# A change to a kernel

A Trainium2 kernel in raw Bass. Each change is traced through the code before it is run; then its result is given, and at the end why.

## The inputs

From the reference program:

~~~python
D_MODEL = 2048
BATCH = 1
SEQ = 128
DEPTH = 1
DEC_BATCH = 1
DEC_SEQ = 256
PAST_LEN = 128
GRID_W = 64
D_MIX = D_MODEL
GLA_WIDTH = D_MIX // 2
GLA_HEADS = 4
GLA_DV = GLA_WIDTH // GLA_HEADS
GLA_DK = GLA_DV // 2
GLA_KDIM = GLA_HEADS * GLA_DK
GLA_RANK = 16
GLA_TAU = 16.0
GLA_CHUNK = 64
HY_WIDTH = D_MIX - GLA_WIDTH
HY_ORDER = 2
HY_SHORT = 3
HY_BANDS = 16
HY_PE_DIM = 1 + 2 * HY_BANDS
HY_FILTER_HIDDEN = 64
HY_TARGET = 1e-2
HY_FAST_PCT = 0.3
HY_SLOW_PCT = 1.5
N_GROUPS = 4
EXP_PER_GROUP = 4
N_EXPERTS = N_GROUPS * EXP_PER_GROUP
TOP_K_IN_GROUP = 2
D_EXPERT = D_MODEL // 4
N_IN_COLS = 2 * GLA_KDIM + 2 * GLA_WIDTH + 2 * GLA_RANK + (HY_ORDER + 1) * HY_WIDTH
EPS = 1e-6
kernel_name = 'hybrid_gla_hyena_hmoe_diffusion_step'
~~~

The reference program's inputs, by name, type and shape:

~~~text
x_prompt: float32 [1, 128, 2048]
x_sample: float32 [1, 256, 2048]
c: float32 [1, 2048]
state_gla_fwd: float32 [1, 1, 4, 128, 256]
state_gla_bwd: float32 [1, 1, 4, 128, 256]
c_ctx: float32 [2048]
w_ada: float32 [1, 2048, 12288]
b_ada: float32 [1, 12288]
g_pre_mix: float32 [1, 2048]
g_post_mix: float32 [1, 2048]
g_pre_ffn: float32 [1, 2048]
g_post_ffn: float32 [1, 2048]
w_in: float32 [1, 2048, 6176]
w_dec_f: float32 [1, 16, 512]
b_dec_f: float32 [1, 512]
w_dec_b: float32 [1, 16, 512]
b_dec_b: float32 [1, 512]
g_gla: float32 [1, 256]
hy_conv_w: float32 [1, 3, 3072]
hy_conv_b: float32 [1, 3072]
hy_w1: float32 [1, 33, 64]
hy_b1: float32 [1, 64]
hy_w2: float32 [1, 64, 64]
hy_b2: float32 [1, 64]
hy_w3: float32 [1, 64, 4096]
hy_freq: float32 [1, 64]
hy_bias: float32 [1, 2, 1024]
g_hy: float32 [1, 1024]
w_out: float32 [1, 2048, 2048]
w_router_grp: float32 [1, 2048, 4]
b_router_grp: float32 [1, 4]
w_router_exp: float32 [1, 2048, 16]
b_router_exp: float32 [1, 16]
w_exp_gate: float32 [1, 16, 2048, 512]
w_exp_up: float32 [1, 16, 2048, 512]
w_exp_down: float32 [1, 16, 512, 2048]
~~~

## The kernel

This version passes the check below. Parts that the changes do not touch are left out, as marked.

~~~python
import math
from contextlib import ExitStack
import numpy as np
import concourse.bass as bass
from concourse import mybir
F32 = mybir.dt.float32
I32 = mybir.dt.int32
ALU = mybir.AluOpType
ACT = mybir.ActivationFunctionType
AX = mybir.AxisListType
P = 128
D = 2048
KT = D // P
SEQ, DEC = 128, 256
NT = (SEQ + DEC) // P
TOK = NT * P
COND = [0, 1, 1]
# ... lines 18 to 22 left out
HALF = HYW // 2
BANDS, HID = 16, 64
PE_DIM = 1 + 2 * BANDS
NG, EPG = 4, 4
NE = NG * EPG
DE = 512
EPS = 1e-6
NCOL = 512
COL_Q, COL_K, COL_V, COL_G = 0, 512, 1024, 2048
COL_LR, COL_HY = 3072, 3104
SLOT = 4096
RING = 3
BLK = 64
MAXB = NE + (2 * TOK - 2) // BLK
# ... lines 37 to 46 left out
def shape_constants():
    ident = np.eye(P, dtype=np.float32)
    tri = np.triu(np.ones((P, P), np.float32), 1)
    sel = np.zeros((P, 2, P), np.float32)
# ... lines 51 to 53 left out
    total = np.zeros((P, 32), np.float32)
    for j in range(4):
        total[32 * j + np.arange(NG + NE), np.arange(NG + NE)] = 1
    rows = np.concatenate([np.arange(BLK) - BLK, BLK * np.arange(MAXB + 2), BLK * np.arange(TOK // BLK) + 0.5,
                           np.full(MAXB + 1, TOK / P)])
# ... lines 59 to 65 stand in the diff
    masks[:, 0] = same & (i[:, None] <= i[None, :])
    masks[:, 1] = same & (i[:, None] >= i[None, :])
# ... lines 68 to 83 left out
    return dict(k_base=base, k_masks=masks, k_dft=dft.astype(np.float32).reshape(P, -1), k_pe=pe, k_decay=decay)
N_ROWS = BLK + MAXB + 2 + TOK // BLK + MAXB + 1
# ... lines 86 to 88 left out
    def op(self, ins, sem=None):
        sem = self.step if sem is None else sem
        ins.then_inc(sem, 1)
        self.n[sem.name] = self.n.get(sem.name, 0) + 1
        self.last = (sem, self.n[sem.name])
    def sync(self):
        self.e.wait_ge(*self.last)
ARENA = 26624
MIX = 6144
AT_ARENA = RING * SLOT
# ... lines 99 to 104 left out
def build(nc, T):
    ctx = ExitStack()
    with ctx:
        def sb(name, shape, dt=F32):
            return ctx.enter_context(nc.sbuf_tensor("s_" + name, shape, dt))
        sems = {}
        def S(name):
            if name not in sems:
                sems[name] = ctx.enter_context(nc.semaphore(name))
            return sems[name]
        mem = sb("mem", [P, MEM])
        ring_mem = mem[:, 0:AT_ARENA]
        arena = mem[:, AT_ARENA:AT_HT]
# ... lines 118 to 130 stand in the diff
        decs = sb("decs", [P, 2, HEADS, NCH])
        wpair = sb("wpair", [P, 2, NT])
# ... lines 133 to 136 left out
        ident, tri = base[:, 0:P], base[:, P:2 * P]
        sel = base[:, 2 * P:4 * P].rearrange("p (c m) -> p c m", c=2)
        total = base[:, 4 * P:4 * P + 32]
        at_row = 4 * P + 32
        pos_row = base[:, at_row:at_row + BLK]
        blk_row = base[:, at_row + BLK:at_row + BLK + MAXB + 2]
        over_row = base[:, at_row + BLK + MAXB + 2:at_row + BLK + MAXB + 2 + TOK // BLK]
# ... lines 144 to 149 stand in the diff
            assert start + n <= ARENA, (start, n)
            v = arena[0:rows, start:start + n]
            if len(shape) == 1:
                return v
            names = "abcde"[:len(shape)]
            sizes = dict(zip(names, shape))
            return v.rearrange(f"p ({' '.join(names)}) -> p {' '.join(names)}", **sizes)
        x_sb = region(2 * MIX, NT, D)
        y_sb = region(3 * MIX, NT, D)
        h_tm = region(0, NT, D)
        w1s = region(24576, HID, rows=PE_DIM)
# ... lines 161 to 167 stand in the diff
        wlr = region(21504, KT, 2 * RANK)
        wdec = region(22016, 2, NCOL)
# ... lines 170 to 192 left out
        biasr = region(25600, HALF)
        def at(start, *shape, rows=P):
# ... lines 195 to 200 stand in the diff
        rT = hdn[:, :]
        def small(*shape):
# ... lines 203 to 236 left out
        y_dram = nc.dram_tensor("y_slots", [Y_ROWS + 1, D], F32).ap()
        gate_dram = nc.dram_tensor("gate_rows", [2, D], F32).ap()
        prompt_gate = nc.dram_tensor("prompt_gate", [1, D], F32).ap()
        x_rows = [T["x_prompt"][0], T["x_sample"][0, 0:P], T["x_sample"][0, P:2 * P]]
        out_rows = [T["y_prompt"][0], T["y_sample"][0, 0:P], T["y_sample"][0, P:2 * P]]
        uses, used = {}, {b: [] for b in range(8)}
# ... lines 243 to 245 left out
        def wait_read(eng, reader, key):
            eng.wait_ge(S(f"free_{reader}{uses[key][0]}"), nth_read(reader, key))
        def take(pe, bank, key, readers=("dve",)):
            assert key not in uses, key
            if used[bank]:
                for r in uses[used[bank][-1]][1]:
                    wait_read(pe, r, used[bank][-1])
            uses[key] = (bank, readers, len(used[bank]) + 1)
            used[bank].append(key)
        def filled(key):
            return S(f"full{uses[key][0]}")
        def read(eng, key):
            bank, _, nth = uses[key]
            eng.wait_ge(S(f"full{bank}"), nth)
            return bank
        def freed(reader, key):
            return S(f"free_{reader}{uses[key][0]}")
        loads, released = [], []
        def slot_view(slot):
# ... lines 265 to 271 stand in the diff
            return slot_view(slot).rearrange("p (k n) -> p k n", k=8)
        def slot_done(ins, key=None):
            if key is None:
                n = 1 + sum(s is S("ring_used") for s, _ in released)
                ins.then_inc(S("ring_used"), 1)
                released.append((S("ring_used"), n))
            else:
                ins.then_inc(filled(key), 1)
                released.append((filled(key), uses[key][2]))
        def w_block(w, row0, col0):
            return w[row0:row0 + 8 * P, col0:col0 + NCOL].rearrange("(k p) n -> p k n", p=P)
        w_ada, w_in, w_out = T["w_ada"][0], T["w_in"][0], T["w_out"][0]
# ... lines 284 to 297 stand in the diff
        def piece_src(n):
            q, a, b = chunk_place(n // PIECES)
            rows = n % PIECES * 2 * P
            cols = q * D + 2 * a * NCOL
            return w_ada[rows:rows + 2 * P, cols:cols + 2 * NCOL].rearrange("(k p) (j c) -> p k j c", p=P, c=NCOL)[
                :, :, :, b * 256:(b + 1) * 256]
# ... lines 304 to 310 stand in the diff
            return mem[:, at_:at_ + 2 * NCOL].rearrange("p (c n) -> p c n", c=2)
        def chunk_key(m):
# ... lines 313 to 316 left out
        @block.tensor
# ... lines 318 to 332 stand in the diff
                take(pe, bank, key)
                pe.wait_ge(S("chunk_ready"), m + 1)
                for c in range(2):
                    for j in range(2):
                        r = 32 * (2 * a + j)
                        mi = mm(ps[r:r + 32, bank, b * 256:(b + 1) * 256], one_col[:, c, :],
# ... lines 339 to 384 stand in the diff
                v = next_slot(pe, w_block(w, kh * 8 * P, col0))
                for m_ in range(n):
                    bk = f"{key}_{m_}"
                    if kh == 0:
                        take(pe, banks[m_], bk, readers)
                    if m_ == 2 and between:
# ... lines 391 to 398 stand in the diff
                        else:
                            m = mm(ps[:, banks[m_], :], hT[:, kk, m_ * P:(m_ + 1) * P], v[:, k, :],
                                   start=(kk == 0), stop=(kk == KT - 1))
                        if k == 7 and (m_ < n - 1 or kh == 0):
                            if kh == 1:
                                m.then_inc(filled(bk), 1)
# ... lines 405 to 411 left out
                if (key, kh) in ADA_SUMS:
                    ada_sum(ADA_SUMS[key, kh])
# ... lines 414 to 420 stand in the diff
                j = k % 4
                m = mm(ps[32 * j:32 * j + 32, 4, 0:TOK], wlr[:, k, :], hT[:, k, :], start=(k < 4), stop=(k >= KT - 4),
                       skip_group_check=True)
            m.then_inc(filled("lr"), 1)
            wait_read(pe, "act", "lr")
            pe.wait_ge(S("in_dec"), 128)
            for d in range(2):
                for h in range(HEADS):
                    take(pe, 4 + h % 2, f"la{d}{h}", ("act", "dve"))
                    mm(ps[:, 4 + h % 2, 0:TOK], wdec[:, d, h * DK:(h + 1) * DK], lrT,
                       start=True, stop=True).then_inc(filled(f"la{d}{h}"), 1)
# ... lines 432 to 434 left out
            for d in range(2):
                pe.wait_ge(S("ks_ready"), d + 1)
                for t in range(NT):
# ... lines 438 to 440 left out
                    m.then_inc(filled(f"ks{d}{t}"), 1)
# ... lines 442 to 478 left out
            def gla_head(h):
                yield from gla_updates(h)
                gla_scores(h, 0)
                yield
                for t in range(NT):
                    if t + 1 < NT:
                        gla_scores(h, t + 1)
                    gla_output(h, t)
                    yield
# ... lines 488 to 571 left out
            def turn_y(g, banks):
                pe.wait_ge(*((S("ygla_ready"), NT * HEADS), (S("yhy_ready"), NT))[g])
                for kt in range(8):
                    bank = banks[kt % 2]
                    take(pe, bank, f"yT{g}{kt}", ("act",))
                    for t in range(NT):
                        src = gtm[:, t, kt * P:(kt + 1) * P] if g == 0 else \
                            z2[:, t, kt // 4, (kt % 4) * P:(kt % 4 + 1) * P]
                        toks = slice(t * P, (t + 1) * P) if g == 0 or t == 0 else slice(SEQ + t - 1, TOK, 2)
                        m = tr(ps[:, bank, toks], src, ident)
                    m.then_inc(filled(f"yT{g}{kt}"), 1)
# ... lines 583 to 592 left out
            mod_columns(3, 6)
            out_half(0, 1)
# ... lines 595 to 601 stand in the diff
                for g in range(4):
# ... lines 603 to 606 left out
                    for i in range(4):
                        kt = 4 * g + i
                        m = tr(ps[:, bank, i * P:(i + 1) * P], h_tm[:, t, kt * P:(kt + 1) * P], ident)
                    m.then_inc(filled(key), 1)
            def route(t):
# ... lines 612 to 616 left out
                toks = slice(t * P, (t + 1) * P)
# ... lines 618 to 621 left out
                if t == NT - 1:
                    m.then_inc(filled("routerT"), 1)
# ... lines 624 to 792 left out
            stored_rows(ORDER[2], 4, range(4))
# ... lines 794 to 807 stand in the diff
                pieces[0] += 1
                if n < 4:
                    sp.wait_ge(*released[max(i for i in range(KT) if loads[i][0] == 2)])
                else:
                    sp.wait_ge(S("piece_used"), n - 3)
                v = piece_view(n).rearrange("p k (j c) -> p k j c", j=2)
                for j in range(2):
                    sp.dma_start(v[:, :, j, :], piece_src(n)[:, :, j, :]).then_inc(S(f"piece{n % 4}"), 16)
            for i, (slot, src) in enumerate(loads):
                before = [n for n in range(i) if loads[n][0] == slot]
                if before:
                    sp.wait_ge(*released[before[-1]])
                v = slot_view(slot)
                if len(src.shape) == 3:
# ... lines 822 to 829 stand in the diff
                if j < 4:
                    w = (wu, wg)[j % 2][e].rearrange("(p k) n -> p k n", k=KT)[:, 8 * (j // 2):8 * (j // 2) + 8, :]
# ... lines 832 to 834 left out
                sp.dma_start(weights(e, j), w).then_inc(S(f"w{i}"), 16)
            wait_read(sp, "dve", "c32")
            load_weights(0, 3)
            sp.wait_ge(S("piece_used"), CHUNKS * PIECES)
            load_weights(0, 2)
            for s in (1, 0):
                sp.wait_ge(*released[max(i for i in range(len(loads)) if loads[i][0] == s)])
                load_weights(0, s)
            sp.wait_ge(S("x2_ready"), NT)
            load_weights(0, 4)
            load_weights(1, 1)
            for t in range(NT):
                if t == NT - 1:
                    sp.wait_ge(filled("h223"), uses["h223"][2])
                    load_weights(1, 2)
                wait_read(sp, "act", f"h2{t}3")
                sp.dma_start(h_dram[t * P:(t + 1) * P, :], h_tm[:, t, :]).then_inc(S("h_stored"), 16)
# ... lines 852 to 864 left out
            for n, t in enumerate(ORDER[:2]):
                sp.wait_ge(S("out_ready"), n + 1)
                sp.dma_start(out_rows[t], yga[t][0]).then_inc(S("out_done"), 16)
            for half in range(2):
                c = slice(half * (D // 2), (half + 1) * (D // 2))
                sp.wait_ge(S("out_ready"), half + 3)
                sp.dma_start(out_rows[ORDER[2]][:, c], yga[ORDER[2]][0][:, c]).then_inc(S("out_done"), 16)
            sp.wait_ge(S("out_done"), 16 * (NT + 1))
        @block.gpsimd
        def _(pool):
# ... lines 875 to 887 left out
            g.op(nc.gpsimd.memset(reset[:, :].rearrange("p (c s) -> p c s", s=CHUNK)[:, :, 0:1], 0.0), S("pool_const"))
# ... lines 889 to 898 stand in the diff
                           ).then_inc(S("in_lr"), 16)
            pool.wait_ge(S("wdec_zero"), 1)
            for j in range(4):
                r = 32 * j
                pool.dma_start(wdec[r:r + RANK, 0, :], T["w_dec_f"][0]).then_inc(S("in_dec"), 16)
                pool.dma_start(wdec[r + RANK:r + 2 * RANK, 1, :], T["w_dec_b"][0]).then_inc(S("in_dec"), 16)
            pool.dma_start(masks[:, :, :], T["k_masks"]).then_inc(S("in_masks"), 16)
# ... lines 906 to 912 left out
            for h in range(HEADS):
# ... lines 914 to 917 left out
                for d, name in enumerate(("state_gla_fwd", "state_gla_bwd")):
                    pool.dma_start(Sst[:, d, 2, :], T[name][0, 0, h]).then_inc(S("in_s0"), 16)
                wait_read(pool, "dve", f"upd{h}11")
                for d, name in enumerate(("new_fwd", "new_bwd")):
                    pool.dma_start(T[name][0, 0, h], Sst[:, d, 1, :]).then_inc(S("state_out"), 16)
            for i in range(3):
                rows = slice((NE - 1) * BLK + i * DEC, (NE - 1) * BLK + (i + 1) * DEC)
                pool.dma_start(y_dram[rows, :], T["x_sample"][0]).then_inc(S("y_filled"), 16)
            pool.wait_ge(S("in_base"), 16)
# ... lines 927 to 930 left out
            pool.dma_start(decay, T["k_decay"][:, :, 0:HALF]).then_inc(S("in_decay"), 16)
            pool.dma_start(dft, T["k_dft"].rearrange("p (i m) -> p i m", m=P)).then_inc(S("in_dft"), 16)
            for hb in range(2):
                for o in range(2):
                    ho = 2 * hb + o
                    cols = slice(hb * HALF, (hb + 1) * HALF)
                    if ho > 0:
                        pool.wait_ge(S("taps_read"), ho)
                        load_w3(hb, o)
                        if ho == 2:
# ... lines 941 to 947 stand in the diff
            wait_read(pool, "dve", "c32")
            for t in range(NT):
                pool.dma_start(x_sb[:, t, :], x_rows[t]).then_inc(S("in_x_again"), 16)
            pool.wait_ge(S("gate_rows"), 32)
            wait_read(pool, "act", "yT17")
# ... lines 953 to 959 stand in the diff
            g.sync()
            wrg, wre = T["w_router_grp"][0], T["w_router_exp"][0]
            pool.dma_start(wr[:, :, 0:NG], wrg.rearrange("(k p) n -> p k n", p=P)).then_inc(S("in_router"), 16)
            pool.dma_start(wr[:, :, NG:NG + NE], wre.rearrange("(k p) n -> p k n", p=P)).then_inc(S("in_router"), 16)
            pool.dma_start(br[:, 0:NG], T["b_router_grp"].broadcast_to([P, NG])).then_inc(S("in_router"), 16)
            pool.dma_start(br[:, NG:NG + NE], T["b_router_exp"].broadcast_to([P, NE])).then_inc(S("in_router"), 16)
# ... lines 966 to 1004 left out
        def _(act):
            a = Engine(act, S("act_step"))
# ... lines 1007 to 1012 stand in the diff
            for dst, src in ((w1s, T["hy_w1"][0]), (w2s[:, 0:HID], T["hy_w2"][0]), (w2s[:, HID:2 * HID], T["hy_w2"][0]),
                             (pe_sb, T["k_pe"]), (fcol[0:HID, 0:1], T["hy_b1"].rearrange("a h -> h a")),
# ... lines 1015 to 1028 stand in the diff
            def roots(col, n, width):
                a.sync()
                s = stat[:, col:col + n]
                a.op(A(s, s, ACT.Sqrt, bias=stat[:, 62:63], scale=1.0 / width), S("rms"))
            act.wait_ge(S("in_x"), 16 * NT)
            for t in range(NT):
# ... lines 1035 to 1047 stand in the diff
                a.op(A(dst, ps[:, b, 0:n], func), freed("act", key))
            for m_ in range(4):
# ... lines 1050 to 1083 left out
            def conv_middle(hb, part, m_):
                key, c = f"hy{hb}{part}_{m_}", part * 8 + hb * 4 + m_
                b = read(act, key)
                a.op(A(hyT[:, m_, :], ps[:, b, 0:TOK], ACT.Identity, bias=colB[:, 72 + c:73 + c],
                       scale=colB[:, 24 + c:25 + c]), freed("act", key))
# ... lines 1089 to 1228 left out
            with act.Fori(0, stored) as b:
# ... lines 1230 to 1234 left out
                rows = y_dram[bass.ds(b * BLK, BLK), :].rearrange("r (a c n) -> r a c n", a=2, c=2)
# ... lines 1236 to 1263 left out
        def _(dve):
# ... lines 1265 to 1267 left out
            def inverse_roots(col, n):
                rms_n[0] += 1
                dve.wait_ge(S("rms"), rms_n[0])
                v.op(ve.reciprocal(stat[:, col:col + n], stat[:, col:col + n]))
# ... lines 1272 to 1278 stand in the diff
                b = read(dve, key)
                u, n = ftmp[0:n_rows, 0, :], ftmp[0:n_rows, 1, :]
                v.op(ve.tensor_scalar(u, ps[0:n_rows, b, 0:TOK], fcol[0:n_rows, bcol:bcol + 1], fcol[0:n_rows, 2:3],
                                      ALU.add, ALU.mult),
                     freed("dve", key))
                v.sync()
                v.op(ve.tensor_scalar(n, u, 1 / (2 * math.pi), MAGIC, ALU.mult, ALU.add))
                v.sync()
                v.op(ve.tensor_scalar(n, n, MAGIC, None, ALU.subtract))
                v.sync()
                v.op(ve.scalar_tensor_tensor(out=u, in0=n, scalar=-TWO_PI_HI, in1=u, op0=ALU.mult, op1=ALU.add))
                v.sync()
# ... lines 1291 to 1316 stand in the diff
                    v.op(ve.tensor_tensor(mod[:, q, :], mod[:, q, :], g, ALU.mult), S("mod_ready"))
            def ada_steps():
                for m in range(CHUNKS):
                    before = [i for i in range(m) if SUMS_AT[i] == SUMS_AT[m]]
                    if before:
                        bank, _, nth = uses[chunk_key(before[-1])]
                        dve.wait_ge(S(f"full{bank}"), nth)
                    for i in range(PIECES):
                        n = PIECES * m + i
                        dve.wait_ge(S(f"piece{n % 4}"), 32 * (n // 4 + 1))
                        for k in range(2):
                            for c in range(2):
                                w, scale, o = piece_view(n)[:, k, :], sT[:, 2 * i + k, c:c + 1], chunk_sums(m)[:, c, :]
# ... lines 1330 to 1341 left out
            ada = ada_steps()
# ... lines 1343 to 1369 stand in the diff
                    wait_read(dve, "act", f"la{d}{h}")
# ... lines 1371 to 1406 left out
            run(20)
# ... lines 1408 to 1414 stand in the diff
                        dve.wait_ge(S("state_out"), 32 * h)
                    if i == 2:
                        dve.wait_ge(S("in_s0"), 32 * (h + 1))
                    for d in range(2):
                        c, old, new = SCAN[d][i]
                        key = f"upd{h}{i}{d}"
                        upd, sem = ps[:, read(dve, key), 0:DV], freed("dve", key)
# ... lines 1422 to 1439 left out
            def meanwhile(h, event):
                if h == 2:
                    run(1)
# ... lines 1443 to 1449 stand in the diff
                meanwhile(h, 4)
                for t in range(NT):
                    if t + 1 < NT:
                        mask_scores(h, t + 1)
                    gate_output(h, t)
                    meanwhile(h, 5 + t)
# ... lines 1456 to 1550 left out
            dve.wait_ge(S("in_masks"), 16)
# ... lines 1552 to 1559 stand in the diff
            gla_head(3)
# ... lines 1561 to 1594 left out
            def h_columns2(t, groups=(1, 3)):
                for g in groups:
                    b = read(dve, f"h2T{t}{g}")
                    for i in range(4):
                        kt = 4 * g + i
# ... lines 1600 to 1816 left out
    T = {name: nc.dram_tensor("in_" + name, a.shape, mybir.dt.from_np(a.dtype), kind="ExternalInput").ap()
         for name, a in arrays.items()}
    for name, shape in _OUTS:
        T[name] = nc.dram_tensor("out_" + name, shape, F32, kind="ExternalOutput").ap()
# ... lines 1821 to 1823 left out
~~~

## The check

Each version is built for the chip and then run in the instruction-level simulator with its race detector on. The run must end, and the outputs must be finite and agree with the reference within bounds. A version can fail by a data race, a semaphore race, a deadlock, NaN or inf, wrong values, a read of memory that it has not written, or a refusal by the build. The simulator fills memory that was never written with NaN and refuses most reads of bytes that still belong to an earlier tile.

## Change 1, to the kernel above

~~~diff
--- before.py
+++ after.py
@@ -59,7 +59,11 @@
     rows[BLK + MAXB + 2] = -0.5
     tokens = np.arange(P)[:, None] + P * np.arange(NT)[None, :] - TOK
     lower = (np.arange(P) >= BLK)[:, None]
-    base = np.concatenate([ident, tri, sel.reshape(P, 2 * P), total, np.tile(rows, (P, 1)), tokens, lower], 1).astype(np.float32)
+    conds = np.zeros((P, 32), np.float32)
+    for j in range(4):
+        for c in range(2):
+            conds[32 * j + c, c] = 1
+    base = np.concatenate([ident, tri, sel.reshape(P, 2 * P), total, np.tile(rows, (P, 1)), tokens, lower, conds], 1).astype(np.float32)
     masks = np.zeros((P, 2, P), np.int32)
     i = np.arange(P)
     same = (i[:, None] // CHUNK) == (i[None, :] // CHUNK)
@@ -118,13 +122,13 @@
         hT = mem[:, AT_HT:AT_MOD].rearrange("p (k t) -> p k t", k=KT)
         mod = mem[:, AT_MOD:AT_GAIN].rearrange("p (q n) -> p q n", q=6)
         gain = mem[:, AT_GAIN:MEM].rearrange("p (q n) -> p q n", q=4)
-        base = sb("base", [P, 4 * P + 32 + N_ROWS + NT + 1])
+        base = sb("base", [P, 4 * P + 32 + N_ROWS + NT + 1 + 32])
         masks = sb("masks", [P, 2, P], I32)
         ones = sb("ones", [P, P])
         attm = sb("attm", [P, 2, 2, P])
         sT = sb("sT", [P, KT, 32])
         modT = sb("modT", [P, 2, 2, KT])
-        colA = sb("colA", [P, 50])
+        colA = sb("colA", [P, 98])
         colB = sb("colB", [P, 96])
         hdn = sb("hdn", [P, TOK])
         stat = sb("stat", [P, 64])
@@ -144,6 +148,7 @@
         none_row = base[:, at_row + N_ROWS - MAXB - 1:at_row + N_ROWS]
         tok_less = base[:, at_row + N_ROWS:at_row + N_ROWS + NT]
         second_half = base[:, at_row + N_ROWS + NT:at_row + N_ROWS + NT + 1]
+        conds = base[:, at_row + N_ROWS + NT + 1:at_row + N_ROWS + NT + 33]
         ps = ctx.enter_context(nc.psum_tensor("ps", [P, 8, NCOL], F32))
         def region(start, *shape, rows=P):
             n = int(np.prod(shape))
@@ -161,7 +166,7 @@
         w2s = region(24640, 2 * HID, rows=HID)
         pe_sb = region(24768, TOK, rows=PE_DIM)
         ftmp = region(23552, 2, TOK)
-        rowsA = region(25856, P, rows=50)
+        rowsA = region(25856, P, rows=98)
         rowsB = region(25984, P, rows=96)
         reset = region(26112, TOK)
         one_col = region(26496, 2, 32)
@@ -195,6 +200,8 @@
             v = mem[0:rows, start:start + int(np.prod(shape))]
             names = "abc"[:len(shape)]
             return v.rearrange(f"p ({' '.join(names)}) -> p {' '.join(names)}", **dict(zip(names, shape)))
+        wq = [at(AT_ARENA + MIX, 8, NCOL), at(AT_ARENA + 2 * MIX + 1024, 8, NCOL)]
+        ada_rows = at(AT_ARENA + 3 * MIX + 1024, 2, NCOL)
         wr = at(AT_GAIN, KT, 32)
         br = mem[:, AT_GAIN + 512:AT_GAIN + 512 + NG + NE]
         rt_at = [AT_GAIN + 544]
@@ -265,7 +272,7 @@
             return ring_mem[:, SLOT * slot:SLOT * (slot + 1)]
         def next_slot(pe, src):
             i = len(loads)
-            slot = i % RING if i < KT else (i - KT + 1) % 2
+            slot = i % RING if i < 8 else i % 2
             nth = 1 + sum(n == slot for n, _ in loads)
             loads.append((slot, src))
             pe.wait_ge(S(f"ring{slot}"), 16 * nth)
@@ -284,14 +291,15 @@
         SCAN = [[(0, None, 0), (1, 0, 1), (2, 2, 3), (3, 3, 4), (4, 4, 5)],
                 [(1, None, 0), (0, 0, 1), (5, 2, 3), (4, 3, 4), (3, 4, 5)]]
         STATE_IN = [{1: 0, 2: 2, 3: 3, 4: 4, 5: 5}, {0: 0, 5: 2, 4: 3, 3: 4, 2: 5}]
-        ADA_BANK = 6
-        ADA_KEYS = ["ada0", "ada1", "ada2", "ada3", "ada4", "ada5"]
+        SHIFT, SCALE = 0, 1
+        Q_LOAD_AFTER = {3: 0, 9: 1}
         CHUNKS, PIECES = 16, 8
-        ADA_SUMS = {("q", 1): 0, ("k", 1): 1, ("v0", 1): 2, ("v1", 0): 3, ("v1", 1): 4, ("g0", 0): 5, ("g0", 1): 6,
-                    ("g1", 0): 7, ("g1", 1): 8, ("hy00", 1): 9, ("hy01", 1): 10, ("hy10", 0): 12,
+        ADA_SUMS = {("k", 0): 0, ("k", 1): 1, ("v0", 1): 2, ("v1", 0): 3, ("v1", 1): 4, ("g0", 0): 5, ("g0", 1): 6,
+                    ("g1", 0): 7, ("hy00", 0): 8, ("hy00", 1): 9, ("hy01", 1): 10, ("hy10", 0): 12,
                     ("wo1", 0): 13, ("wo2", 0): 14, ("wo2", 1): 15}
-        PIECES_AFTER = {1: 8, 2: 8, 3: 3, 4: 6, 5: 4, 6: 7, 7: 7, 8: 8, 9: 9, 10: 7, 11: 5, 12: 4, 13: 6, 14: 4,
-                        15: 6, 16: 4, 17: 8, 18: 2, 20: 2, 22: 2, 24: 2, 25: 4, 27: 4, 28: 6, 29: 2}
+        PIECES_AFTER = {7: 2, 9: 1, 10: 1, 11: 1, 12: 1, 13: 1, 14: 1, 16: 4, 17: 3, 18: 6, 19: 4, 20: 7, 21: 7, 22: 8,
+                        23: 9, 24: 8, 25: 6, 26: 5, 27: 6, 28: 4, 29: 7, 30: 4, 31: 8, 32: 2, 34: 2, 36: 2, 38: 2,
+                        39: 4, 41: 4, 42: 6, 43: 2}
         assert sum(PIECES_AFTER.values()) == CHUNKS * PIECES
         def chunk_place(m):
             return 2 + m // 4, m // 2 % 2, m % 2
@@ -304,7 +312,7 @@
         def piece_view(n):
             at_ = 2 * SLOT + n % 4 * (SLOT // 4)
             return mem[:, at_:at_ + SLOT // 4].rearrange("p (k n) -> p k n", k=2)
-        SUMS_AT = [{1: AT_ARENA + 2 * MIX, 3: AT_ARENA, 5: AT_ARENA + 1536, 7: AT_ARENA, 8: AT_ARENA + 1536,
+        SUMS_AT = [{0: AT_ARENA + 3 * MIX, 1: AT_ARENA + 2 * MIX, 3: AT_ARENA, 5: AT_ARENA + 1536, 7: AT_ARENA, 8: AT_ARENA + 1536,
                     10: AT_ARENA + 1536, 14: AT_ARENA + MIX}.get(m, AT_MOD) for m in range(CHUNKS)]
         def chunk_sums(m):
             at_ = SUMS_AT[m]
@@ -318,15 +326,9 @@
         def _(pe):
             mm, tr = nc.tensor.matmul, nc.tensor.transpose
             pe.wait_ge(S("in_base"), 16)
-            pe.wait_ge(S("in_rowsA"), 16 * 6)
+            pe.wait_ge(S("in_rowsA"), 16 * 9)
             take(pe, 5, "colA")
-            tr(ps[:, 5, 0:50], rowsA, ident[0:50, 0:50]).then_inc(filled("colA"), 1)
-            pe.wait_ge(S("in_rowsB"), 32)
-            take(pe, 4, "colB")
-            tr(ps[:, 4, 0:96], rowsB, ident[0:96, 0:96]).then_inc(filled("colB"), 1)
-            pe.wait_ge(S("in_mlp"), 16 * 9)
-            take(pe, 3, "hid1")
-            mm(ps[0:HID, 3, 0:TOK], w1s, pe_sb, start=True, stop=True).then_inc(filled("hid1"), 1)
+            tr(ps[:, 5, 0:98], rowsA, ident[0:98, 0:98]).then_inc(filled("colA"), 1)
             def ada_sum(m):
                 q, a, b = chunk_place(m)
                 key, bank = chunk_key(m), 7
@@ -339,46 +341,85 @@
                                 chunk_sums(m)[:, c, j * 256:(j + 1) * 256], start=(c == 0), stop=(c == 1),
                                 skip_group_check=True)
                 mi.then_inc(filled(key), 1)
-            ada_at = [0]
-            def ada_step():
-                third, k = divmod(ada_at[0], KT)
-                ada_at[0] += 1
-                w = next_slot(pe, w_ada[k * P:(k + 1) * P, third * SLOT:(third + 1) * SLOT])
-                for n in range(8):
-                    bank, j = ADA_BANK + n // 4, n % 4
-                    key = ADA_KEYS[third * 2 + n // 4]
-                    if k == 0 and j == 0:
-                        take(pe, bank, key)
-                    m = mm(ps[32 * j:32 * j + 32, bank, :], sT[:, k, :], w[:, n, :], start=(k == 0),
-                           stop=(k == KT - 1), skip_group_check=True)
-                    if k == KT - 1 and n == 3:
-                        m.then_inc(filled(key), 1)
-                slot_done(m, key if k == KT - 1 else None)
+            def ada_step(g, i):
+                kh, q = i // 2, (SCALE, SHIFT)[i % 2]
+                w = next_slot(pe, w_block(w_ada, kh * 8 * P, q * D + g * NCOL))
+                bank, key = (6 if g % 2 == 0 else 4) + q, f"ada{g}{q}"
+                if kh == 0:
+                    take(pe, bank, key, ("act",))
+                for kk in range(8):
+                    k, j = 8 * kh + kk, kk % 4
+                    m = mm(ps[32 * j:32 * j + 32, bank, :], sT[:, k, :], w[:, kk, :], start=(k < 4), stop=(k >= KT - 4),
+                           skip_group_check=True)
+                slot_done(m, key if kh == 1 else None)
+            def ada_columns(g):
+                bank, key = 6 if g % 2 == 0 else 4, f"cols{g}"
+                for q in range(2):
+                    wait_read(pe, "act", f"ada{g}{q}")
+                take(pe, bank, key)
+                for q in range(2):
+                    for i in range(4):
+                        at_ = 32 * (4 * q + i)
+                        m = mm(ps[:, bank, at_:at_ + 32], ada_rows[:, q, i * P:(i + 1) * P], conds, start=True, stop=True,
+                               skip_group_check=True)
+                m.then_inc(filled(key), 1)
             def x_turn(kt):
                 take(pe, kt % 2, f"xT{kt}", ("act",))
                 for t in range(NT):
                     m = tr(ps[:, kt % 2, t * P:(t + 1) * P], h_tm[:, t, kt * P:(kt + 1) * P], ident)
                 m.then_inc(filled(f"xT{kt}"), 1)
-            pe.wait_ge(S("sT_ready"), 2)
-            for k in range(KT):
-                ada_step()
-                if k == KT - 8:
-                    pe.wait_ge(S("hid_ready"), 1)
-                    take(pe, 3, "hid2")
-                    mm(ps[:, 3, 0:TOK], w2s, ftmp[0:HID, 1, :], start=True, stop=True).then_inc(filled("hid2"), 1)
-                    pe.wait_ge(S("x_scaled"), NT)
-                if KT - 8 <= k < KT - 1:
-                    for kt in range(3 * (k - KT + 8), min(KT, 3 * (k - KT + 8) + 3)):
-                        x_turn(kt)
             def mod_columns(q, bank):
                 take(pe, bank, f"modT{q}")
                 for m_ in range(4):
                     m = tr(ps[:, bank, m_ * P:(m_ + 1) * P], mod[:, q, m_ * P:(m_ + 1) * P], ident)
                 m.then_inc(filled(f"modT{q}"), 1)
-            wait_read(pe, "dve", ADA_KEYS[0])
-            mod_columns(0, 2)
-            pe.wait_ge(S("mod_ready"), 1)
-            mod_columns(1, 3)
+            def q_products(g, m_):
+                for kt in range(4 * g, 4 * g + 4):
+                    if m_ == 0:
+                        pe.wait_ge(S("h_modulated"), kt + 1)
+                    m = mm(ps[:, m_, 0:TOK], wq[kt // 8][:, kt % 8, m_ * P:(m_ + 1) * P], hT[:, kt, :],
+                           start=(kt == 0), stop=(kt == KT - 1))
+                if g == 3:
+                    m.then_inc(filled(f"q_{m_}"), 1)
+            pe.wait_ge(S("sT_ready"), 2)
+            ada_step(0, 0)
+            pe.wait_ge(S("in_rowsB"), 32)
+            take(pe, 4, "colB")
+            tr(ps[:, 4, 0:96], rowsB, ident[0:96, 0:96]).then_inc(filled("colB"), 1)
+            ada_step(0, 1)
+            ada_step(0, 2)
+            ada_step(0, 3)
+            pe.wait_ge(S("in_mlp"), 16 * 9)
+            take(pe, 3, "hid1")
+            mm(ps[0:HID, 3, 0:TOK], w1s, pe_sb, start=True, stop=True).then_inc(filled("hid1"), 1)
+            pe.wait_ge(S("x_scaled"), NT)
+            for kt in range(KT):
+                x_turn(kt)
+                if kt == 3:
+                    ada_columns(0)
+                    ada_step(1, 0)
+                if kt == 9:
+                    ada_step(1, 1)
+            pe.wait_ge(S("hid_ready"), 1)
+            take(pe, 3, "hid2")
+            mm(ps[:, 3, 0:TOK], w2s, ftmp[0:HID, 1, :], start=True, stop=True).then_inc(filled("hid2"), 1)
+            pe.wait_ge(S("in_q0"), 16)
+            for g in range(4):
+                if g == 2:
+                    pe.wait_ge(S("in_q1"), 16)
+                for m_ in range(4):
+                    if g == 0:
+                        take(pe, m_, f"q_{m_}", ("act",))
+                    q_products(g, m_)
+                    if g == 3:
+                        continue
+                    if m_ == 2:
+                        ada_columns(g + 1)
+                    elif m_ < 2:
+                        ada_step(g + 1, 2 + m_)
+                    elif g < 2:
+                        ada_step(g + 2, 0)
+                        ada_step(g + 2, 1)
             def project_half(key, kind, w, col0, kh, readers=("act",), between=None, banks=(0, 1, 2, 3),
                              head=iter(()), turn=iter(())):
                 n = 4 if kind == "fm" else NT
@@ -391,8 +432,6 @@
                         between()
                     for k in range(8):
                         kk = kh * 8 + k
-                        if key == "q" and m_ == 0:
-                            pe.wait_ge(S("h_modulated"), kk + 1)
                         if kind == "fm":
                             m = mm(ps[:, banks[m_], 0:TOK], v[:, k, m_ * P:(m_ + 1) * P], hT[:, kk, :],
                                    start=(kk == 0), stop=(kk == KT - 1))
@@ -414,7 +453,6 @@
             def project(key, kind, w, col0, readers=("act",), banks=(0, 1, 2, 3)):
                 for kh in range(2):
                     project_half(key, kind, w, col0, kh, readers, None, banks)
-            project("q", "fm", w_in, COL_Q)
             pe.wait_ge(S("in_lr"), 16)
             take(pe, 4, "lr", ("act",))
             for k in range(KT):
@@ -595,7 +633,7 @@
             out_half(1, 1)
             out_half(2, 0)
             out_half(2, 1)
-            pe.wait_ge(S("mod_ready"), 3)
+            pe.wait_ge(S("mod_ready"), 2)
             mod_columns(4, 6)
             def turn_h2(t):
                 pe.wait_ge(S("x2_scaled"), t + 1)
@@ -794,14 +832,10 @@
             kept_rows(ORDER[2], 4)
         @block.sync
         def _(sp):
-            def small_loads():
-                sp.dma_start(rowsA[0:16, :], T["c_ctx"].rearrange("(k p) -> k p", p=P)).then_inc(S("in_rowsA"), 16)
-                sp.dma_start(rowsA[16:32, :], T["c"][0].rearrange("(k p) -> k p", p=P)).then_inc(S("in_rowsA"), 16)
-                sp.dma_start(rowsA[32:40, :], T["g_hy"][0].rearrange("(k p) -> k p", p=P)).then_inc(S("in_rowsA"), 16)
-                sp.dma_start(rowsA[40:42, :], T["g_gla"][0].rearrange("(k p) -> k p", p=P)).then_inc(S("in_rowsA"), 16)
-                sp.dma_start(rowsA[42:46, :], T["b_dec_f"][0].rearrange("(k p) -> k p", p=P)).then_inc(S("in_rowsA"), 16)
-                sp.dma_start(rowsA[46:50, :], T["b_dec_b"][0].rearrange("(k p) -> k p", p=P)).then_inc(S("in_rowsA"), 16)
-                sp.dma_start(base[:, :], T["k_base"]).then_inc(S("in_base"), 16)
+            def load_q(kh):
+                if kh == 1:
+                    sp.wait_ge(S("x_scaled"), NT)
+                sp.dma_start(wq[kh], w_block(w_in, kh * 8 * P, COL_Q)).then_inc(S(f"in_q{kh}"), 16)
             pieces = [0]
             def load_piece():
                 n = pieces[0]
@@ -822,8 +856,10 @@
                     v = v.rearrange("p (k n) -> p k n", k=8)
                 sp.dma_start(v, src).then_inc(S(f"ring{slot}"), 16)
                 if i == 0:
-                    small_loads()
-                for _ in range(PIECES_AFTER.get(i - KT, 0)):
+                    sp.dma_start(base[:, :], T["k_base"]).then_inc(S("in_base"), 16)
+                if i in Q_LOAD_AFTER:
+                    load_q(Q_LOAD_AFTER[i])
+                for _ in range(PIECES_AFTER.get(i, 0)):
                     load_piece()
             wu, wg, wd = T["w_exp_up"][0], T["w_exp_gate"][0], T["w_exp_down"][0]
             def load_weights(e, j):
@@ -889,10 +925,10 @@
             pool.wait_ge(S("rows_zero"), 2)
             bias = T["b_ada"][0].rearrange("(q j n) -> j q n", j=4, n=NCOL)
             for c in range(2):
-                pool.dma_start(mod[c:P:32, :, :], bias).then_inc(S("in_rows"), 16)
-            for i, name in enumerate(("g_pre_mix", "g_post_mix", "g_pre_ffn", "g_post_ffn")):
+                pool.dma_start(mod[c:P:32, 2:, :], bias[:, 2:, :]).then_inc(S("in_rows"), 16)
+            for i, name in enumerate(("g_post_mix", "g_pre_ffn", "g_post_ffn")):
                 for c in range(2):
-                    pool.dma_start(gain[c:P:32, i, :], T[name].rearrange("a (j n) -> (a j) n", j=4)
+                    pool.dma_start(gain[c:P:32, i + 1, :], T[name].rearrange("a (j n) -> (a j) n", j=4)
                                    ).then_inc(S("in_rows"), 16)
             pool.wait_ge(S("h_modulated"), 1)
             pool.dma_start(wlr, w_in[:, COL_LR:COL_LR + 2 * RANK].rearrange("(k p) n -> p k n", p=P)
@@ -941,7 +977,7 @@
                             pool.dma_start(decay, T["k_decay"][:, :, cols]).then_inc(S("in_decay"), 16)
                         pool.wait_ge(S("G_done"), ho)
                     pool.dma_start(biasr, T["hy_bias"][0, o:o + 1, cols].broadcast_to([P, HALF])).then_inc(S("in_bias"), 16)
-            pool.wait_ge(S("mod_ready"), 2)
+            pool.wait_ge(S("mod_ready"), 1)
             for c in range(2):
                 pool.dma_start(gate_dram[c].rearrange("(j n) -> j n", j=4), mod[c:P:32, 2, :]
                                ).then_inc(S("gate_rows"), 16)
@@ -953,7 +989,7 @@
             for t in range(NT):
                 pool.dma_start(y_sb[:, t, :], gate_dram[COND[t]:COND[t] + 1, :].broadcast_to([P, D])
                                ).then_inc(S("in_gate"), 16)
-            pool.wait_ge(S("mod_ready"), 4)
+            pool.wait_ge(S("mod_ready"), 3)
             pool.dma_start(prompt_gate.rearrange("o (j n) -> (o j) n", j=4), mod[0:P:32, 5, :]
                            ).then_inc(S("prompt_gate_row"), 16)
             g.op(nc.gpsimd.memset(wr, 0.0))
@@ -1007,6 +1043,14 @@
             A = nc.scalar.activation
             def load(dst, src, sem):
                 act.dma_start(dst, src).then_inc(S(sem), 16)
+            b_ada = T["b_ada"][0]
+            for rows, src in ((slice(0, 16), T["c_ctx"]), (slice(16, 32), T["c"][0]), (slice(32, 40), T["g_hy"][0]),
+                              (slice(40, 42), T["g_gla"][0]), (slice(42, 46), T["b_dec_f"][0]),
+                              (slice(46, 50), T["b_dec_b"][0]), (slice(50, 66), b_ada[0:D]),
+                              (slice(66, 82), b_ada[D:2 * D]), (slice(82, 98), T["g_pre_mix"][0])):
+                load(rowsA[rows, :], src.rearrange("(k p) -> k p", p=P), "in_rowsA")
+            for t in range(NT):
+                load(x_sb[:, t, :], x_rows[t], "in_x")
             load(rowsB[0:72, :], T["hy_conv_w"][0].rearrange("j (m p) -> (j m) p", p=P), "in_rowsB")
             load(rowsB[72:96, :], T["hy_conv_b"][0].rearrange("(m p) -> m p", p=P), "in_rowsB")
             b2, freq = T["hy_b2"].rearrange("a h -> h a"), T["hy_freq"].rearrange("a h -> h a")
@@ -1015,14 +1059,10 @@
                              (fcol[0:HID, 1:2], b2), (fcol[HID:P, 1:2], b2), (fcol[0:HID, 2:3], freq),
                              (fcol[HID:P, 2:3], freq)):
                 load(dst, src, "in_mlp")
-            for t in range(NT):
-                load(x_sb[:, t, :], x_rows[t], "in_x")
             wait_read(act, "dve", "colA")
             act.wait_ge(S("sT_zero"), 1)
             for c in range(2):
                 a.op(A(sT[:, :, c], colA[:, 16 * c:16 * c + 16], ACT.Silu), S("sT_ready"))
-            act.wait_ge(S("sin_arg"), 1)
-            a.op(A(ftmp[0:HID, 1, :], ftmp[0:HID, 0, :], ACT.Sin), S("hid_ready"))
             def squares(src, junk, col):
                 a.sync()
                 a.op(A(junk, src, ACT.Square, accum_out=stat[:, col:col + 1]))
@@ -1035,13 +1075,24 @@
                 squares(x_sb[:, t, :], h_tm[:, t, :], t)
             act.wait_ge(S("eps_ready"), 1)
             roots(0, NT, D)
+            def x_column(kt):
+                b = read(act, f"xT{kt}")
+                a.op(A(hT[:, kt, :], ps[:, b, 0:TOK], ACT.Copy), freed("act", f"xT{kt}"))
+            def ada_copy(g):
+                if g > 0:
+                    act.wait_ge(filled(f"cols{g - 1}"), uses[f"cols{g - 1}"][2])
+                for q in (SCALE, SHIFT):
+                    b = read(act, f"ada{g}{q}")
+                    a.op(A(ada_rows[:, q, :], ps[:, b, :], ACT.Copy), freed("act", f"ada{g}{q}"))
+            ada_copy(0)
+            act.wait_ge(S("sin_arg"), 1)
+            a.op(A(ftmp[0:HID, 1, :], ftmp[0:HID, 0, :], ACT.Sin), S("hid_ready"))
+            for kt in range(KT):
+                x_column(kt)
             act.wait_ge(S("sin_arg"), 2)
             a.op(A(hdn[:, :], ftmp[:, 0, :], ACT.Sin), S("hdn_ready"))
-            def h_columns(name):
-                for kt in range(KT):
-                    b = read(act, f"{name}{kt}")
-                    a.op(A(hT[:, kt, :], ps[:, b, 0:TOK], ACT.Copy), freed("act", f"{name}{kt}"))
-            h_columns("xT")
+            for g in range(1, 4):
+                ada_copy(g)
             def copy_out(key, dst, func=ACT.Copy):
                 b = read(act, key)
                 n = dst.shape[-1]
@@ -1272,7 +1323,7 @@
                 v.sync()
             v.op(ve.memset(stat[:, 62:63], EPS), S("eps_ready"))
             b = read(dve, "colA")
-            v.op(ve.tensor_copy(colA[:, :], ps[:, b, 0:50]), freed("dve", "colA"))
+            v.op(ve.tensor_copy(colA[:, :], ps[:, b, 0:98]), freed("dve", "colA"))
             b = read(dve, "colB")
             v.op(ve.tensor_copy(colB[:, :], ps[:, b, 0:96]), freed("dve", "colB"))
             def sine_argument(key, bcol, n_rows):
@@ -1291,26 +1342,19 @@
                 v.op(ve.scalar_tensor_tensor(out=u, in0=n, scalar=-TWO_PI_LO, in1=u, op0=ALU.mult, op1=ALU.add))
                 v.sync()
                 v.op(ve.tensor_scalar(u, u, PI_SAFE, -PI_SAFE, ALU.min, ALU.max), S("sin_arg"))
-            dve.wait_ge(S("in_mlp"), 16 * 9)
-            sine_argument("hid1", 0, HID)
             def mod_chunk(m):
                 if m == 0:
-                    dve.wait_ge(S("in_rows"), 16 * 10)
+                    dve.wait_ge(S("in_rows"), 16 * 8)
                 b = read(dve, chunk_key(m))
                 q, a, h = chunk_place(m)
                 r, cols = slice(64 * a, 64 * a + 64), slice(256 * h, 256 * h + 256)
                 v.op(ve.tensor_tensor(mod[r, q, cols], mod[r, q, cols], ps[r, b, cols], ALU.add),
                      freed("dve", chunk_key(m)))
             def mod_row(q):
-                dve.wait_ge(S("in_rows"), 16 * 10)
-                if q < 2:
-                    b = read(dve, ADA_KEYS[q])
-                    v.op(ve.tensor_tensor(mod[:, q, :], mod[:, q, :], ps[:, b, :], ALU.add), freed("dve", ADA_KEYS[q]))
-                if q % 3 == 0:
-                    return
-                v.sync()
-                g = gain[:, {1: 0, 2: 1, 4: 2, 5: 3}[q], :]
-                if q % 3 == 1:
+                dve.wait_ge(S("in_rows"), 16 * 8)
+                v.sync()
+                g = gain[:, {2: 1, 4: 2, 5: 3}[q], :]
+                if q == 4:
                     v.op(ve.scalar_tensor_tensor(out=mod[:, q, :], in0=mod[:, q, :], scalar=1.0, in1=g, op0=ALU.add,
                                                  op1=ALU.mult), S("mod_ready"))
                 else:
@@ -1343,27 +1387,43 @@
             def run(n):
                 for _ in range(n):
                     next(ada)
-            inverse_roots(0, NT)
-            for t in range(NT):
-                v.op(ve.tensor_scalar(h_tm[:, t, :], x_sb[:, t, :], stat[:, t:t + 1], None, ALU.mult), S("x_scaled"))
-            sine_argument("hid2", 1, P)
-            mod_row(0)
-            mod_row(1)
             def mod_columns(q, i):
                 b = read(dve, f"modT{q}")
                 v.op(ve.tensor_copy(modT[:, i, :, :].rearrange("p c (j m) -> p c j m", j=4),
                                     ps[:, b, :].rearrange("p (m j r) -> p r j m", m=4, j=4)[:, 0:2, :, :]),
                      freed("dve", f"modT{q}"))
-            mod_columns(0, 0)
-            mod_columns(1, 1)
-            v.sync()
-            wait_read(dve, "act", f"xT{KT - 1}")
-            for kt in range(KT):
-                for c, toks in ((0, slice(0, SEQ)), (1, slice(SEQ, TOK))):
-                    v.op(ve.tensor_scalar(hT[:, kt, toks], hT[:, kt, toks], modT[:, 1, c, kt:kt + 1],
-                                          modT[:, 0, c, kt:kt + 1], ALU.mult, ALU.add),
-                         S("h_modulated") if c == 1 else None)
-            run(26)
+            def modulate(g):
+                kts = slice(4 * g, 4 * g + 4)
+                key = f"cols{g}"
+                b = read(dve, key)
+                sums = ps[:, b, 0:256].rearrange("p (q i n) -> p q n i", q=2, n=32)[:, :, 0:2, :]
+                col = lambda at_: colA[:, at_ + 4 * g:at_ + 4 * g + 4].unsqueeze(1).to_broadcast([P, 2, 4])
+                shift, scale = modT[:, 0, :, kts], modT[:, 1, :, kts]
+                v.op(ve.tensor_tensor(scale, sums[:, SCALE], col(66), ALU.add))
+                v.op(ve.tensor_tensor(shift, sums[:, SHIFT], col(50), ALU.add), freed("dve", key))
+                v.sync()
+                v.op(ve.scalar_tensor_tensor(out=scale, in0=scale, scalar=1.0, in1=col(82), op0=ALU.add, op1=ALU.mult))
+                v.sync()
+                for kt in range(4 * g, 4 * g + 4):
+                    wait_read(dve, "act", f"xT{kt}")
+                    for c, toks in ((0, slice(0, SEQ)), (1, slice(SEQ, TOK))):
+                        v.op(ve.tensor_scalar(hT[:, kt, toks], hT[:, kt, toks], modT[:, 1, c, kt:kt + 1],
+                                              modT[:, 0, c, kt:kt + 1], ALU.mult, ALU.add),
+                             S("h_modulated") if c == 1 else None)
+            inverse_roots(0, NT)
+            for t in range(NT):
+                v.op(ve.tensor_scalar(h_tm[:, t, :], x_sb[:, t, :], stat[:, t:t + 1], None, ALU.mult), S("x_scaled"))
+            dve.wait_ge(S("in_mlp"), 16 * 9)
+            sine_argument("hid1", 0, HID)
+            modulate(0)
+            sine_argument("hid2", 1, P)
+            modulate(1)
+            run(4)
+            modulate(2)
+            run(8)
+            modulate(3)
+            run(4)
+            run(2)
             for d in range(2):
                 for h in range(HEADS):
                     b = read(dve, f"la{d}{h}")
@@ -1408,7 +1468,7 @@
             mod_chunk(5)
             run(16)
             mod_chunk(6)
-            run(4)
+            run(6)
             def state_updates(h):
                 for i in range(5):
                     if i == 1 and h > 0:
@@ -1443,7 +1503,7 @@
                     if event % 2 == 1:
                         short_conv(0, 0, event // 2)
                 else:
-                    run((2, 1, 2, 1, 1, 1, 2, 2)[event])
+                    run((2, 2, 2, 2, 1, 1, 2, 2)[event])
             def gla_head(h):
                 state_updates(h)
                 mask_scores(h, 0)
@@ -1552,8 +1612,8 @@
             wait_read(dve, "act", "g0_2")
             mod_chunk(7)
             gla_head(0)
+            gla_head(1)
             mod_chunk(8)
-            gla_head(1)
             wait_read(dve, "act", "g1_2")
             gla_head(2)
             mod_chunk(9)
~~~

### Trace

1. The hunks in order.
   - `base` gains 32 columns, `conds`. `colA` and `rowsA` grow from 50 to 98.
   - Views `wq` and `ada_rows` are placed in the arena.
   - `next_slot` uses three slots for i < 8, then two. `ADA_SUMS`, `PIECES_AFTER` and `SUMS_AT[0]` are retabulated.
   - On the tensor engine, shift and scale are computed in four groups (`ada_step`, `ada_columns`) on banks 4 to 7. q is computed by `q_products` on banks 0 to 3.
   - `mod_ready` waits drop by one. Row loads move to the scalar queue, and q loads go to sync.
   - Pool loads `mod` rows 2 and up and three gains: 2 + 6 = 8 DMAs.
   - ACT adds `ada_copy`. DVE adds `modulate(g)`, and the `run` counts change.

2. `conds`: are the columns aligned? The concatenation order is rows, tokens (NT), lower (1), conds (32). The view starts at `at_row + N_ROWS + NT + 1`, which agrees. `conds[32j+c, c] = 1` sums the four quadrant partials of condition c.

3. `rowsA`: nine DMAs fill 16+16+8+2+4+4+16+16+16 = 98 rows, and PE waits for `16 * 9`. The transpose uses `ident[0:98, 0:98]` and DVE copies 98 columns. b_ada shift is at 50, scale at 66 and gain at 82, as `col(50)`, `col(66)` and `col(82)` read them.

4. Arena overlaps, in offsets from AT_ARENA.
   - wq[0] is 6144–10240, wq[1] 13312–17408, ada_rows 19456–20480. Chunk 0 sums end at 19456 and chunk 1 sums are 12288–13312. These are disjoint.
   - wq[1] lies on `x_sb` (12288–18432). `load_q(1)` waits for `x_scaled` at NT. That follows DVE's reads of x and, through `rms`, ACT's squares, so the overlap closes.
   - The q destination views are left out, so no clash with them can be shown.

5. Ring. Calls run (0,0..3) = i 0–3, (1,0),(1,1) = 4,5, then in the g loop 6,7 | 8,9 | 10,11 | 12,13 | 14,15. That is 16 = KT. Slot 2 is used by i = 2 and 5. Pieces begin after i = 7, and the first four wait on `released` for i = 5. For i = 8 the slot is 0, last used by 6, and `before[-1]` finds it. `PIECES_AFTER` sums to 128.

6. Banks.
   - Group 0: shift 6, scale 7, cols0 6. Group 1: 4 and 5 after colB and colA, cols1 4. Group 2: scale on 7 after ACT's ada01, shift on 6 after DVE's cols0. Group 3: 5 and 4 similarly. `lr` on 4 waits for cols3.
   - Do start flags destroy partials? Each quadrant j starts at k = j and ends at k = 12 + j. The Trainium skill's PSUM page puts the clear at bank × written quadrants, so the four quadrants are independent. `ada_columns` products are single matmuls with start and stop, so a cleared bit costs nothing. q owns banks 0–3.

7. `ada_rows` reuse: `ada_copy(g)` waits for `cols{g-1}` full, after PE's read. `ada_columns` waits for ACT's release of both banks. All 128 partitions are written, since the sT product covers 32 rows in each quadrant.

8. `modulate`. PSUM columns are 32(4q+i)+c. The rearrangement yields q, c, i, so sums[:, SCALE] is [P,2,4], matching `modT[:, 1, :, kts]`. Feature index 512g+128i+p gives kt = 4g+i. Each op has at most one PSUM operand. `freed` sits on the second read, and the first precedes it on DVE, whose queue the Trainium skill's PSUM page calls strict FIFO. Sync precedes both dependent uses.

9. Early deadlock? DVE needs cols0. PE issues it after x_turn(3), which needs ACT's x_column(1). ACT first waits for `sin_arg` 1, from DVE's hid1 work, whose matmul precedes the turns. `ada_copy(1)` waits for `sin_arg` 2, given after modulate(0). hid2 was issued before `q_products(0, 0)`. q_3 on bank 3 waits for hid2, which DVE reads before modulate(1). No cycle appears.

10. Pieces against DVE: is `run(4)` four pieces? With one step per piece, 18 steps before the la loop need pieces 15–17, which come after load 18. That load needs k's first half, which PE issues after la, and la02 needs DVE. That would be a cycle.

11. The step size is tested on the unchanged design. The old code ran 26 before la, while loads up to 19 give 8+8+3 = 19 pieces, so it would have stalled too. The body has two k iterations per piece, so a half-piece step fits; the yield line is left out. Then 18 steps are 9 pieces, available after load 16. run(4) needs 2 (after load 7), the next 8 reach 6 (load 12), and the next 4 reach 8 (load 14). This correction removes the cycle.

12. Step balance. 26 becomes 4+8+4+2 = 18 (−8). run(4) becomes run(6) (+2). The `meanwhile` tuple goes from 12 to 14 for heads 0, 1 and 3 (+6). The net is 0. Before mod_chunk(7) the tally is six lower; after head 0 it is four lower, and mod_chunk(8) moves behind head 1, as its PE sum moves to `("hy00", 0)`. Runs in lines 1371–1406 are not printed, so the exact margin cannot be formed.

13. Supply for PE sums: ("k",1) needs 16 pieces and load 17 gives 15. The rest come after load 18, whose slot was released by load 16. ("v0",1) needs 24 of 25, ("g1",0) 64 of 64, ("hy00",0) 72 of 75. These close.

14. `mod_ready` is now incremented by rows 2, 4 and 5, making 1, 2, 3. PE waits 2 for row 4 and pool waits 1 and 3 for rows 2 and 5. DVE's `in_rows` count of 8 matches the eight DMAs. The default sums at AT_MOD use mod rows 0 and 1, no longer loaded.

15. Forecast: no printed line leads to a failure. The riskiest new access is the load of wq[1] over `x_sb`, closed by `sp.wait_ge(S("x_scaled"), NT)`. The remaining risk is a stall in the rebalanced steps or a clash with an unprinted arena view. A pass is the likelier outcome.

Verdict before the run: it passes the check (chance of passing: 77 in 100).

### Result

The version passed the check.

## Why change 1 passed

A near version deadlocked:

~~~text
DeadlockException: Deadlock detected!
simulate(): machine quiescent with 6 timeline(s) still parked — deadlock:
  Core 0: DVE waits for PE, PE waits for DVE.
  The program has branches, so an instruction said to be still to come may never run.
  Core 0: DVE is stuck at I-7891 (TensorCopy, kernel.py:1392): full6 (Sem111) is 41 and must be >= 42. PE I-2122 (Matmult, kernel.py:374) would add 1, but comes 4 instructions after I-2118, where PE is stuck; 4 more instructions would add to it.
[cut]
~~~

From that version to this one:

~~~diff
--- before.py
+++ after.py
@@ -634,5 +634,5 @@
             out_half(2, 0)
             out_half(2, 1)
-            pe.wait_ge(S("mod_ready"), 3)
+            pe.wait_ge(S("mod_ready"), 2)
             mod_columns(4, 6)
             def turn_h2(t):
@@ -978,5 +978,5 @@
                         pool.wait_ge(S("G_done"), ho)
                     pool.dma_start(biasr, T["hy_bias"][0, o:o + 1, cols].broadcast_to([P, HALF])).then_inc(S("in_bias"), 16)
-            pool.wait_ge(S("mod_ready"), 2)
+            pool.wait_ge(S("mod_ready"), 1)
             for c in range(2):
                 pool.dma_start(gate_dram[c].rearrange("(j n) -> j n", j=4), mod[c:P:32, 2, :]
@@ -990,5 +990,5 @@
                 pool.dma_start(y_sb[:, t, :], gate_dram[COND[t]:COND[t] + 1, :].broadcast_to([P, D])
                                ).then_inc(S("in_gate"), 16)
-            pool.wait_ge(S("mod_ready"), 4)
+            pool.wait_ge(S("mod_ready"), 3)
             pool.dma_start(prompt_gate.rearrange("o (j n) -> (o j) n", j=4), mod[0:P:32, 5, :]
                            ).then_inc(S("prompt_gate_row"), 16)
~~~

Removing `mod_row(0)` and `mod_row(1)` also removes one `mod_ready` increment. The old code incremented it for rows 1, 2, 4 and 5. The new `mod_row` increments it only for rows 2, 4 and 5, so the total falls from 4 to 3. So that each wait still counts its own row, every later threshold falls by one: `pe.wait_ge(S("mod_ready"), 2)` before `mod_columns(4, 6)`, and on Pool 1 for row 2 and 3 for row 5. The passing version does this.

The near version kept 3, 2 and 4. DVE was parked in a TensorCopy with full6 at 41 of 42. The missing increment was PE I-2122, four instructions after I-2118. `mod_columns` issues four transposes, and only the last carries `filled(f"modT{q}")`. So I-2118 is likely the stale wait for 3, whose third increment belongs to row 5, likely later on DVE behind that copy. The calls for rows 2, 4 and 5 are not printed, but the message's "DVE waits for PE, PE waits for DVE" fits.

Pool's threshold 4 exceeds all three increments and could never be met; no printed message shows Pool there. The rule comes from the code and the message: a wait must count only increments issued ahead of what it blocks.

On a chip. No chip run of this version is shown, and a pass in the simulator leaves that open.

The trace in hindsight. The forecast was right. Step 14 decided it: it recounts "rows 2, 4 and 5, making 1, 2, 3" and matches the thresholds 2, 1 and 3, exactly the lines the near version lacked. Step 15 ranks the `wq[1]` load as riskiest, though the run points to `mod_ready`. Step 10's feared cycle was withdrawn by step 11, which recounts correctly. Step 11 rested on the unprinted yield of `ada_steps`, step 12 on unprinted runs, step 4 partly on unprinted views, and step 14 on the unprinted order of the `mod_row` calls. The pass settles, for the simulator, the doubts about a stall in the rebalanced steps and a clash with an unprinted arena view.

To carry over. When a change removes a block that increments a counting semaphore, recount the increments left and check every later threshold on every engine, including whether the increment awaited comes before the instruction that the wait holds up.
